# Tidy-up of the run-count tensor, unused names and unused return values across the hybrid SSD/MLA/MoE block kernel

A Trainium2 kernel in raw Bass, reviewed for correctness before it was run.

## The reference

~~~python
import math
import jax, jax.numpy as jnp
from jax import lax
import numpy as np
D_MODEL = 1024
BATCH = 1
SEQ = 256
DEPTH = 1
CHUNK = 64
EPS = 1e-6
SSD_D_INNER = D_MODEL
SSD_HEAD_DIM = 64
SSD_HEADS = SSD_D_INNER // SSD_HEAD_DIM
SSD_GROUPS = 2
SSD_HEADS_PER_GROUP = SSD_HEADS // SSD_GROUPS
SSD_STATE = 128
SSD_CONV = 4
SSD_CONV_DIM = SSD_D_INNER + 2 * SSD_GROUPS * SSD_STATE
MLA_HEADS = 8
MLA_Q_RANK = 384
MLA_KV_RANK = 256
MLA_NOPE = 128
MLA_ROPE = 64
MLA_QK_DIM = MLA_NOPE + MLA_ROPE
MLA_V = 128
ROPE_BASE = 10000.0
Q_BLOCK = 128
N_EXPERTS = 32
TOP_K = 4
EXPERT_FF = D_MODEL
SWIGLU_ALPHA = 1.702
SWIGLU_LIMIT = 7.0
MOE_BLOCK = 128
N_BRANCHES = 2
OFF_XBC = SSD_D_INNER
OFF_DT = OFF_XBC + SSD_CONV_DIM
OFF_QLAT = OFF_DT + SSD_HEADS
OFF_KVLAT = OFF_QLAT + MLA_Q_RANK
OFF_KROPE = OFF_KVLAT + MLA_KV_RANK
OFF_GATE = OFF_KROPE + MLA_ROPE
IN_DIM = OFF_GATE + N_BRANCHES * D_MODEL
kernel_name = 'hybrid_ssd_mla_moe_block'
def rms_norm(x, gain):
    xf = x.astype(jnp.float32)
    y = xf * lax.rsqrt(jnp.mean(xf * xf, axis=-1, keepdims=True) + EPS)
    return y.astype(x.dtype) * gain
def rope_tables(seq):
    pos = jnp.arange(seq, dtype=jnp.float32)
    inv = ROPE_BASE ** (-jnp.arange(0, MLA_ROPE, 2, dtype=jnp.float32) / MLA_ROPE)
    ang = pos[:, None] * inv[None, :]
    return jnp.cos(ang), jnp.sin(ang)
def apply_rope(x, cos, sin):
    half = MLA_ROPE // 2
    x1, x2 = x[..., :half], x[..., half:]
    c = cos[None, :, None, :].astype(x.dtype)
    s = sin[None, :, None, :].astype(x.dtype)
    return jnp.concatenate([x1 * c - x2 * s, x2 * c + x1 * s], axis=-1)
def ssd_scan(x, dt, a, bm, cm):
    b, s = x.shape[0], x.shape[1]
    nc = s // CHUNK
    xc = x.reshape(b, nc, CHUNK, SSD_GROUPS, SSD_HEADS_PER_GROUP, SSD_HEAD_DIM)
    dtc = dt.reshape(b, nc, CHUNK, SSD_GROUPS, SSD_HEADS_PER_GROUP)
    xdt = xc * dtc[..., None]
    da = (dtc * a.reshape(SSD_GROUPS, SSD_HEADS_PER_GROUP)).transpose(0, 3, 4, 1, 2)
    bc = bm.reshape(b, nc, CHUNK, SSD_GROUPS, SSD_STATE)
    cc = cm.reshape(b, nc, CHUNK, SSD_GROUPS, SSD_STATE)
    a_cum = jnp.cumsum(da, axis=-1)
    seg = a_cum[..., :, None] - a_cum[..., None, :]
    tri = jnp.tril(jnp.ones((CHUNK, CHUNK), dtype=bool))
    lmat = jnp.exp(jnp.where(tri, seg, -jnp.inf))
    cb = jnp.einsum('bclgn,bcsgn->bgcls', cc, bc)
    y_diag = jnp.einsum('bgecls,bcsgep->bclgep', cb[:, :, None] * lmat, xdt)
    decay_states = jnp.exp(a_cum[..., -1:] - a_cum)
    states = jnp.einsum('bcsgn,bgecs,bcsgep->cbgepn', bc, decay_states, xdt)
    chunk_decay = jnp.moveaxis(jnp.exp(a_cum[..., -1]), -1, 0)
    def step(h, inp):
        st, dec = inp
        return dec[..., None, None] * h + st, h
    _, prev = lax.scan(step, jnp.zeros_like(states[0]), (states, chunk_decay))
    y_off = jnp.einsum('bclgn,cbgepn,bgecl->bclgep', cc, prev, jnp.exp(a_cum))
    return (y_diag + y_off).reshape(b, s, SSD_HEADS, SSD_HEAD_DIM)
def ssd_branch(z, xbc, dt_raw, conv_w, conv_b, dt_bias, a_log, d_skip, g_out):
    b, s, _ = xbc.shape
    xbc = lax.conv_general_dilated(
        xbc, conv_w[:, None, :].astype(xbc.dtype), window_strides=(1,),
        padding=[(SSD_CONV - 1, 0)], dimension_numbers=('NWC', 'WIO', 'NWC'),
        feature_group_count=SSD_CONV_DIM) + conv_b
    xbc = jax.nn.silu(xbc)
    xs = xbc[..., :SSD_D_INNER]
    bm = xbc[..., SSD_D_INNER:SSD_D_INNER + SSD_GROUPS * SSD_STATE]
    cm = xbc[..., SSD_D_INNER + SSD_GROUPS * SSD_STATE:]
    xh = xs.reshape(b, s, SSD_HEADS, SSD_HEAD_DIM).astype(jnp.float32)
    dt = jax.nn.softplus(dt_raw.astype(jnp.float32) + dt_bias.astype(jnp.float32))
    a = -jnp.exp(a_log.astype(jnp.float32))
    y = ssd_scan(xh, dt, a,
                 bm.reshape(b, s, SSD_GROUPS, SSD_STATE).astype(jnp.float32),
                 cm.reshape(b, s, SSD_GROUPS, SSD_STATE).astype(jnp.float32))
    y = y + d_skip.astype(jnp.float32)[:, None] * xh
    y = y.reshape(b, s, SSD_D_INNER).astype(z.dtype) * jax.nn.silu(z)
    y = rms_norm(y.reshape(b, s, SSD_GROUPS, SSD_D_INNER // SSD_GROUPS),
                 g_out.reshape(SSD_GROUPS, SSD_D_INNER // SSD_GROUPS))
    return y.reshape(b, s, SSD_D_INNER)
def mla_branch(q_lat, kv_lat, k_rope, g_q_lat, w_q_up, g_kv_lat, w_kv_up, g_qk_q, g_qk_k):
    b, s, _ = q_lat.shape
    q = (rms_norm(q_lat, g_q_lat) @ w_q_up).reshape(b, s, MLA_HEADS, MLA_QK_DIM)
    kv = (rms_norm(kv_lat, g_kv_lat) @ w_kv_up).reshape(b, s, MLA_HEADS, MLA_NOPE + MLA_V)
    k_nope, v = kv[..., :MLA_NOPE], kv[..., MLA_NOPE:]
    k = jnp.concatenate(
        [k_nope, jnp.broadcast_to(k_rope[:, :, None, :], (b, s, MLA_HEADS, MLA_ROPE))], axis=-1)
    q = rms_norm(q, g_qk_q)
    k = rms_norm(k, g_qk_k)
    cos, sin = rope_tables(s)
    q = jnp.concatenate([q[..., :MLA_NOPE], apply_rope(q[..., MLA_NOPE:], cos, sin)], axis=-1)
    k = jnp.concatenate([k[..., :MLA_NOPE], apply_rope(k[..., MLA_NOPE:], cos, sin)], axis=-1)
    q = q.transpose(0, 2, 1, 3)
    k = k.transpose(0, 2, 1, 3)
    v = v.transpose(0, 2, 1, 3)
    scale = MLA_QK_DIM ** -0.5
    chunk_id = jnp.arange(s) // CHUNK
    outs = []
    for j in range(s // Q_BLOCK):
        lo, hi = j * Q_BLOCK, (j + 1) * Q_BLOCK
        sc = jnp.einsum('bhqd,bhkd->bhqk', q[:, :, lo:hi], k[:, :, :hi]).astype(jnp.float32) * scale
        mask = chunk_id[:hi][None, :] <= chunk_id[lo:hi][:, None]
        p = jax.nn.softmax(jnp.where(mask, sc, -jnp.inf), axis=-1)
        outs.append(jnp.einsum('bhqk,bhkd->bhqd', p.astype(v.dtype), v[:, :, :hi]))
    o = jnp.concatenate(outs, axis=2)
    return o.transpose(0, 2, 1, 3).reshape(b, s, MLA_HEADS * MLA_V)
def moe(h, w_router, b_router, w_gate_up, b_gate_up, w_down, b_down):
    t, d = h.shape
    logits = (h @ w_router + b_router).astype(jnp.float32)
    top_vals, top_idx = lax.top_k(logits, TOP_K)
    gates = jax.nn.softmax(top_vals, axis=-1).astype(h.dtype)
    n_assign = t * TOP_K
    flat_e = top_idx.reshape(-1)
    order = jnp.argsort(flat_e)
    sorted_e = flat_e[order]
    tok = order // TOP_K
    gates_sorted = gates.reshape(-1)[order]
    counts = jnp.bincount(flat_e, length=N_EXPERTS)
    padded = ((counts + MOE_BLOCK - 1) // MOE_BLOCK) * MOE_BLOCK
    pad_end = jnp.cumsum(padded)
    pad_start = pad_end - padded
    start = jnp.cumsum(counts) - counts
    dest = pad_start[sorted_e] + (jnp.arange(n_assign) - start[sorted_e])
    n_blocks = -(-n_assign // MOE_BLOCK) + N_EXPERTS
    rows = n_blocks * MOE_BLOCK
    xs = jnp.zeros((rows, d), h.dtype).at[dest].set(h[tok])
    block_e = jnp.minimum(
        jnp.searchsorted(pad_end, jnp.arange(n_blocks) * MOE_BLOCK, side='right'), N_EXPERTS - 1)
    def expert_block(args):
        xb, e = args
        gu = xb @ w_gate_up[e] + b_gate_up[e]
        glu = jnp.minimum(gu[..., :EXPERT_FF], SWIGLU_LIMIT)
        lin = jnp.clip(gu[..., EXPERT_FF:], -SWIGLU_LIMIT, SWIGLU_LIMIT)
        act = glu * jax.nn.sigmoid(SWIGLU_ALPHA * glu) * (lin + 1.0)
        return act @ w_down[e] + b_down[e]
    ys = lax.map(expert_block, (xs.reshape(n_blocks, MOE_BLOCK, d), block_e)).reshape(rows, d)
    y_assign = ys[dest] * gates_sorted[:, None]
    return jax.ops.segment_sum(y_assign, tok, num_segments=t)
def setup_inputs(seed: int = 0) -> dict:
    key = jax.random.key(seed)
    ks = jax.random.split(key, 32)
    f32 = jnp.float32
    L = DEPTH
    def normal(k, shape, fan_in):
        return jax.random.normal(k, shape, f32) * fan_in ** -0.5
    def gain(k, shape):
        return 1.0 + 0.1 * jax.random.normal(k, shape, f32)
    def bias(k, shape):
        return 0.01 * jax.random.normal(k, shape, f32)
    dt0 = jnp.exp(jax.random.uniform(ks[5], (L, SSD_HEADS), f32, math.log(1e-3), math.log(1e-1)))
    return {
        'x': jax.random.normal(ks[0], (BATCH, SEQ, D_MODEL), f32),
        'g_mix': gain(ks[1], (L, D_MODEL)),
        'w_in': normal(ks[2], (L, D_MODEL, IN_DIM), D_MODEL),
        'conv_w': normal(ks[3], (L, SSD_CONV, SSD_CONV_DIM), SSD_CONV),
        'conv_b': bias(ks[4], (L, SSD_CONV_DIM)),
        'dt_bias': dt0 + jnp.log(-jnp.expm1(-dt0)),
        'a_log': jnp.log(jax.random.uniform(ks[6], (L, SSD_HEADS), f32, 1.0, 16.0)),
        'd_skip': gain(ks[7], (L, SSD_HEADS)),
        'g_ssd_out': gain(ks[8], (L, SSD_D_INNER)),
        'w_ssd_out': normal(ks[9], (L, SSD_D_INNER, D_MODEL), SSD_D_INNER),
        'g_q_lat': gain(ks[10], (L, MLA_Q_RANK)),
        'w_q_up': normal(ks[11], (L, MLA_Q_RANK, MLA_HEADS * MLA_QK_DIM), MLA_Q_RANK),
        'g_kv_lat': gain(ks[12], (L, MLA_KV_RANK)),
        'w_kv_up': normal(ks[13], (L, MLA_KV_RANK, MLA_HEADS * (MLA_NOPE + MLA_V)), MLA_KV_RANK),
        'g_qk_q': gain(ks[14], (L, MLA_QK_DIM)),
        'g_qk_k': gain(ks[15], (L, MLA_QK_DIM)),
        'w_mla_out': normal(ks[16], (L, MLA_HEADS * MLA_V, D_MODEL), MLA_HEADS * MLA_V),
        'w_o': normal(ks[17], (L, D_MODEL, D_MODEL), D_MODEL),
        'g_ffn': gain(ks[18], (L, D_MODEL)),
        'w_router': normal(ks[19], (L, D_MODEL, N_EXPERTS), D_MODEL),
        'b_router': bias(ks[20], (L, N_EXPERTS)),
        'w_gate_up': normal(ks[21], (L, N_EXPERTS, D_MODEL, 2 * EXPERT_FF), D_MODEL),
        'b_gate_up': bias(ks[22], (L, N_EXPERTS, 2 * EXPERT_FF)),
        'w_down': normal(ks[23], (L, N_EXPERTS, EXPERT_FF, D_MODEL), EXPERT_FF),
        'b_down': bias(ks[24], (L, N_EXPERTS, D_MODEL)),
    }
def reference(x, g_mix, w_in, conv_w, conv_b, dt_bias, a_log, d_skip, g_ssd_out, w_ssd_out,
              g_q_lat, w_q_up, g_kv_lat, w_kv_up, g_qk_q, g_qk_k, w_mla_out, w_o,
              g_ffn, w_router, b_router, w_gate_up, b_gate_up, w_down, b_down):
    b, s, d = x.shape
    for l in range(DEPTH):
        h = rms_norm(x, g_mix[l])
        proj = h @ w_in[l]
        z = proj[..., :OFF_XBC]
        xbc = proj[..., OFF_XBC:OFF_DT]
        dt_raw = proj[..., OFF_DT:OFF_QLAT]
        q_lat = proj[..., OFF_QLAT:OFF_KVLAT]
        kv_lat = proj[..., OFF_KVLAT:OFF_KROPE]
        k_rope = proj[..., OFF_KROPE:OFF_GATE]
        gate_logits = proj[..., OFF_GATE:]
        y_ssd = ssd_branch(z, xbc, dt_raw, conv_w[l], conv_b[l], dt_bias[l], a_log[l],
                           d_skip[l], g_ssd_out[l]) @ w_ssd_out[l]
        y_mla = mla_branch(q_lat, kv_lat, k_rope, g_q_lat[l], w_q_up[l], g_kv_lat[l],
                           w_kv_up[l], g_qk_q[l], g_qk_k[l]) @ w_mla_out[l]
        g = jax.nn.sigmoid(gate_logits.astype(jnp.float32)).astype(x.dtype)
        merged = g[..., :d] * y_ssd + g[..., d:] * y_mla
        x = x + merged @ w_o[l]
        h2 = rms_norm(x, g_ffn[l]).reshape(b * s, d)
        x = x + moe(h2, w_router[l], b_router[l], w_gate_up[l], b_gate_up[l],
                    w_down[l], b_down[l]).reshape(b, s, d)
    return x
_drawn_inputs = setup_inputs
def setup_inputs(seed=0):
    import zlib
    import numpy as np
    out = dict(_drawn_inputs(seed))
    spreads = {}
    factors = {'conv_b': 3.867, 'b_gate_up': 8.0, 'b_down': 8.0}
    for name, (base, spread) in spreads.items():
        noise = np.random.default_rng([zlib.crc32(name.encode()), seed]).standard_normal(out[name].shape)
        drawn = base * np.exp(spread * noise) if base else spread * noise
        out[name] = __import__('jax').numpy.asarray(drawn.astype(out[name].dtype))
    for name, factor in factors.items():
        out[name] = (out[name] * factor).astype(out[name].dtype)
    return out
~~~

## The kernel before

This version passed the check below.

Parts that the change does not touch are left out, as marked.

~~~python
from contextlib import ExitStack
import numpy as np
import concourse.bass as bass
from concourse import mybir
F32 = mybir.dt.float32
F32R = mybir.dt.float32r
BF16 = mybir.dt.bfloat16
I32 = mybir.dt.int32
U32 = mybir.dt.uint32
ALU = mybir.AluOpType
ACT = mybir.ActivationFunctionType
AX = mybir.AxisListType
P = 128
D = 1024
TOKENS = 256
TT = TOKENS // P
KD = D // P
EPS = 1e-6
HEADS = 16
HD = 64
GROUPS = 2
HG = HEADS // GROUPS
STATE = 128
CONV = 4
XBC = D + 2 * GROUPS * STATE
XC = XBC // P
OFF_XBC = D
OFF_DT = OFF_XBC + XBC
AH = 8
QR, KVR = 384, 256
NOPE, ROPE, VD = 128, 64, 128
QK = NOPE + ROPE
OFF_Q = OFF_DT + HEADS
OFF_KV = OFF_Q + QR
OFF_KR = OFF_KV + KVR
OFF_GATE = OFF_KR + ROPE
CA = HEADS + QR
CB_ = KVR + ROPE
LAT = CA + CB_
SCALE = QK ** -0.5
CHUNK = 64
EXPERTS = 32
TOPK = 4
FF = D
CAP = 64
PASSES = TOKENS // CAP
ARENA = 32964
GE = 4
NG = EXPERTS // GE
ALPHA, LIMIT = 1.702, 7.0
NEG = -1e30
SLOT = 2048
RAW = 6
RING = 8
HIGHS = 4
EJ = 12
HALF = 4
POOL_PLACES = (2, 8)
DVE_PLACES = tuple(j for j in range(EJ) if j not in POOL_PLACES)
POOL_FIRST = sum(j in POOL_PLACES for j in range(6, 10))
DVE_FIRST = HALF - POOL_FIRST
FRONT_SLOTS = (
    [("w_in", k, 4, OFF_DT, CA, "lat1") for k in (0, 4)] + [("w_in", k, 4, OFF_KV, CB_, "lat3") for k in (0, 4)]
    + [("w_in", k, 4, OFF_XBC + 512 * s, 512, f"xbc{2 * s + 1}") for s in range(3) for k in (0, 4)]
    + [("w_in", k, 4, 512 * s, 512, f"z{2 * s + 1}") for s in range(2) for k in (0, 4)]
    + [("w_q_up", 0, 3, 512 * s, 512, f"qup{2 * s + 1}") for s in range(3)]
    + [("w_kv_up", 0, 2, 1024 * s, 1024, f"kvup{4 * s + 3}") for s in range(2)]
    + [("w_in", k, 4, OFF_GATE + 512 * s, 512, f"gate{2 * s + 1}") for s in range(4) for k in (0, 4)]
    + [("w_ssd_out", k, 4, 512 * s, 512, f"ssdout{2 * s + 1}") for s in range(2) for k in (0, 4)]
    + [("w_mla_out", k, 4, 512 * s, 512, f"mlaout{2 * s + 1}") for s in range(2) for k in (0, 4)]
    + [("w_o", k, 4, 512 * s, 512, f"wo{2 * s + 1}") for s in range(2) for k in (0, 4)])
NF = len(FRONT_SLOTS)
PRODUCTS = (
    [(f"hT{n}", "dve") for n in range(4)]
    + [(f"lat{n}", "act") for n in range(4)]
    + [(f"xbc{n}", "act") for n in range(6)]
    + [(f"z{n}", "act") for n in range(4)]
    + [(f"latT{n}", "dve") for n in range(4)]
    + [(f"qup{n}", "act") for n in range(6)]
    + [(f"kvup{n}", "act") for n in range(8)]
    + [(f"gate{n}", "act") for n in range(6)]
    + [(f"xsT{n}", "act") for n in range(4)]
# ... lines 83 to 97 left out
INDEX = {name: n for n, (name, _) in enumerate(PRODUCTS)}
ORDINAL = {name: sum(e == engine for _, e in PRODUCTS[:n]) for n, (name, engine) in enumerate(PRODUCTS)}
SCORES = [(0, 0, 4), (0, 1, 4), (1, 0, 2), (1, 1, 2), (1, 4, 2), (1, 5, 2)]
def build(nc, x, w_in, w_q_up, w_kv_up, w_ssd_out, w_mla_out, w_o, w_router, w_gate_up, w_down,
# ... lines 102 to 105 left out
    with ExitStack() as ctx:
        def sb(name, shape, dt=F32, where=ctx):
            return where.enter_context(nc.sbuf_tensor(name, shape, dt))
        def sem(name):
            return ctx.enter_context(nc.semaphore(name))
# ... lines 111 to 147 left out
        topi = sb("topi", [P, TT, 8], U32)
        topf = sb("topf", [P, TT, 8])
        tg = sb("tg", [P, TT, 8])
        picked = sb("picked", [P, TT, EXPERTS])
        pickedb = sb("pickedb", [P, TT, EXPERTS], BF16)
        gates = sb("gates", [P, TT, EXPERTS + GE])
        gatesT = sb("gatesT", [EXPERTS, TOKENS])
        pos = sb("pos", [P, TT, PASSES * EXPERTS + GE])
        load = sb("load", [P, 4])
        loadi = sb("loadi", [P, 2], I32)
        front = ExitStack()
        arena = sb("arena", [P, ARENA], F32, front)
        at = [0]
        def carve(n, start=None):
            a = at[0] if start is None else start
            if start is None:
                at[0] += n
            return arena[:, a:a + n], a
        hT_, hT_at = carve(2048)
# ... lines 167 to 173 left out
        A_, A = carve(8228)
# ... lines 175 to 177 left out
        assert at[0] <= ARENA
        hT = hT_.rearrange("p (k t) -> p k t", k=KD)
        yT, oT = hT, hT
        lat = lat_.rearrange("p (t n) -> p t n", t=TT)
        qr = lat[:, :, HEADS:HEADS + AH * ROPE]
        xc = xc_.rearrange("p (c t) -> p c t", c=XC)
        qb = q_.rearrange("p (t h n) -> p t h n", t=TT, h=AH)
        kv = kv_.rearrange("p (t h n) -> p t h n", t=TT, h=AH)
        gate = gate_.rearrange("p (t n) -> p t n", t=TT)
        zs = zs_.rearrange("p (t n) -> p t n", t=TT)
        mT = zs_.rearrange("p (k t) -> p k t", k=KD)
        cb = cb_.rearrange("p (n l) -> p n l", n=4)
        xn = carve(2048, A)[0].rearrange("p (t n) -> p t n", t=TT)
        PADW = TOKENS + CONV - 1
        xbcp = carve(XC * PADW, A + 2048)[0].rearrange("p (c t) -> p c t", c=XC)
        conv = carve(XC * TOKENS, A + 2048 + XC * PADW)[0].rearrange("p (c t) -> p c t", c=XC)
        latent_T = carve(1280, A)[0].rearrange("p (k t) -> p k t", k=5)
        xs = carve(2048, A)[0].rearrange("p (t n) -> p t n", t=TT)
        xdt = carve(2048, A + 2048)[0].rearrange("p (t n) -> p t n", t=TT)
# ... lines 197 to 235 left out
        ps = [ctx.enter_context(nc.psum_tensor(f"bank{n}", [P, 512], F32)) for n in range(2)]
        ps2 = ctx.enter_context(nc.psum_tensor("bank23", [P, 2, 512], F32))
        psy = ctx.enter_context(nc.psum_tensor("bank45", [P, 2, 512], F32))
        pst = ctx.enter_context(nc.psum_tensor("bank6", [P, 512], F32))
        psm = ctx.enter_context(nc.psum_tensor("bank7", [P, 512], F32))
        banks = [ps[0][:, :], ps[1][:, :], ps2[:, 0, :], ps2[:, 1, :], psy[:, 0, :], psy[:, 1, :],
                 pst[:, :], psm[:, :]]
        def bank(name):
            return banks[INDEX[name] % 8]
        def sc_bank(p, last=False):
            return (ps[0], ps[1], psm, pst if last else psm)[p][:, :]
        x_in = [sem(f"x_in{t}") for t in range(TT)]
# ... lines 248 to 275 left out
        sq_read = sem("sq_read")
        qk_ms = sem("qk_ms")
        qk_rt = sem("qk_rt")
        qk_inv = sem("qk_inv")
        q_done = sem("q_done")
        k_done = sem("k_done")
        decay_done = sem("decay_done")
        xdt_done = sem("xdt_done")
        mmat_done = sem("mmat_done")
        prev_done = sem("prev_done")
        xskip_done = sem("xskip_done")
        yz_done = sem("yz_done")
        y_sq = sem("y_sq")
        y_ms = sem("y_ms")
        y_rt = sem("y_rt")
        yn_done = sem("yn_done")
        max_done = sem("max_done")
        prob_done = sem("prob_done")
        merged = sem("merged")
# ... lines 295 to 302 left out
        gates_done = sem("gates_done")
        routed = sem("routed")
        w_free = sem("w_free")
        lo_done = sem("lo_done_dve")
# ... lines 307 to 335 left out
        def front_slot(n):
            _, _, kk, _, cols, _ = FRONT_SLOTS[n]
            return raw[:, n % RAW, 0:kk * cols].rearrange("p (k n) -> p k n", k=kk)
        def nth(i, j, last=False):
            return HALF + EJ * i + j - (HALF if last else 0) if i >= 0 else j - 6
        def ring_slot(n):
# ... lines 342 to 354 left out
        def _(sp_):
            for t in range(TT):
                sp_.dma_start(resid[:, t, :], x[P * t:P * t + P, :]).then_inc(x_in[t], 16)
            for n, (name, k0, kk, c0, cols, _) in enumerate(FRONT_SLOTS):
                if n >= RAW:
                    sp_.wait_ge(filled, INDEX[FRONT_SLOTS[n - RAW][5]] + 1)
                src = weights[name].rearrange("(k p) n -> p k n", p=P)[:, k0:k0 + kk, c0:c0 + cols]
                sp_.dma_start(front_slot(n), src).then_inc(raw_in[n % RAW], 16)
            def load_slot(e, n):
                i, j = (n - HALF) // EJ, (n - HALF) % EJ
# ... lines 365 to 372 left out
                else:
                    src = w_down[e + i, j - 4 if j < 6 else j - 8]
                sp_.dma_start(ring_slot(n), src).then_inc(raw_in[n % RING], 16)
            def next_of(e):
                return 0 if isinstance(e, int) and e == EXPERTS - GE else e + GE
            def rest_of_group(G, e, ns=range(RING, HALF + GE * EJ)):
                for n in ns:
                    sp_.wait_ge(w_free, G * (GE * EJ) + n + 1)
                    load_slot(e, n)
            def start_of_group(G, e):
                for n in range(HALF, RING):
                    sp_.wait_ge(w_free, G * (GE * EJ) + n + 1)
                    load_slot(e, n)
            sp_.wait_ge(filled, INDEX["wo3"] + 1)
            for n in range(RING):
                load_slot(0, n)
            sp_.wait_ge(routed, 1)
            runs = sp_.value_load(loadi[0:1, 1:2], min_val=0, max_val=PASSES * EXPERTS)
            with sp_.Fori(0, PASSES) as b:
                with sp_.If(runs > b * EXPERTS):
                    with sp_.Fori(0, NG - 1) as g:
                        rest_of_group(b * NG + g, g * GE)
                        start_of_group(b * NG + g + 1, g * GE + GE)
                    G, e, skipped = b * NG + NG - 1, EXPERTS - GE, nth(GE - 1, 6)
                    rest_of_group(G, e, range(RING, skipped))
                    with sp_.If(runs > b * EXPERTS + EXPERTS):
                        rest_of_group(G, e, range(skipped, HALF + GE * EJ))
                        start_of_group(b * NG + NG, 0)
                    with sp_.Else():
                        for j in (10, 11):
                            n = nth(GE - 1, j, last=True)
                            sp_.wait_ge(w_free, G * (GE * EJ) + n + 1)
                            sp_.dma_start(ring_slot(n), w_down[EXPERTS - 1, j - 8]).then_inc(raw_in[n % RING], 16)
            for t in range(TT):
                sp_.wait_ge(y_added, runs * 2 + 2 * t + 2)
                sp_.dma_start(out[P * t:P * t + P, :], resid[:, t, :]).then_inc(stored, 16)
            sp_.wait_ge(stored, 16 * TT)
        @block.gpsimd
        def _(pool):
# ... lines 412 to 510 left out
                                   ALU.subtract).then_inc(lo_done_pool, 1)
            pool.wait_ge(w_free, RING)
            for j in POOL_PLACES:
                if j in range(6, 10):
                    low_part(0, -1, j)
            pool.memset(giveT[:, :, :], 0.0).then_inc(zeroed, 1)
            pool.wait_ge(filled, INDEX["logitsT"] + 1)
            pool.memset(ysb[:, :, :], 0.0).then_inc(zeroed, 1)
            pool.wait_ge(routed, 1)
            runs = pool.value_load(loadi[0:1, 1:2], min_val=0, max_val=PASSES * EXPERTS)
            localise(0, 0)
            pool.wait_ge(posl_done, 1)
            for i in range(GE):
                give_gates(i)
            def turn(G, i, g, last=False):
                if i == 0:
                    pool.wait_ge(x_filled, G * KD + KD)
                    pool.wait_ge(give_ready, G * GE + GE)
                low_part(G, i, POOL_PLACES[0])
# ... lines 530 to 538 left out
            with pool.Fori(0, PASSES) as b:
                with pool.If(runs > b * EXPERTS):
                    with pool.Fori(0, NG) as g:
                        G = b * NG + g
                        for i in range(GE - 1):
                            turn(G, i, g)
                        with pool.If(runs > G * GE + GE):
                            turn(G, GE - 1, g)
                        with pool.Else():
                            turn(G, GE - 1, g, last=True)
        @block.scalar
        def _(act):
# ... lines 551 to 574 left out
            for n in range(4):
                t, part = n % 2, n // 2
                src = product(act, f"lat{n}")
                a, cols = (0, CA) if part == 0 else (CA, CB_)
                act.activation(lat[:, t, a:a + cols], src[:, 0:cols], ACT.Copy).then_inc(emptied["act"], 1)
            act.wait_ge(emptied["act"], ORDINAL["lat3"] + 1)
            act.wait_ge(xn_done, TT)
# ... lines 582 to 608 left out
            for n in range(6):
                t, s = n % 2, n // 2
                act.activation(qb[:, t].rearrange("p h n -> p (h n)")[:, 512 * s:512 * s + 512],
                               product(act, f"qup{n}"), ACT.Copy).then_inc(emptied["act"], 1)
            for n in range(8):
                t, s = n % 2, n // 2
                act.activation(kv[:, t].rearrange("p h n -> p (h n)")[:, 512 * s:512 * s + 512],
                               product(act, f"kvup{n}"), ACT.Copy).then_inc(emptied["act"], 1)
            act.wait_ge(qk_ms, 1)
            act.activation(qkstat[:, :, :, :], qkstat[:, :, :, :], ACT.Sqrt).then_inc(qk_rt, 1)
# ... lines 619 to 684 left out
            for n in range(4):
                t, h = n % 2, n // 2
                src = product(act, f"mT{n}").rearrange("p (k t) -> p k t", k=4)
                act.activation(mT[:, 4 * h:4 * h + 4, P * t:P * t + P], src, ACT.Copy).then_inc(emptied["act"], 1)
            def gathered(k, G, gather_bank=psm):
                act.wait_ge(x_filled, G * KD + k + 1)
# ... lines 691 to 694 left out
                ins.then_inc(x_out, 1)
            def high_part(G, i, j, last=False):
                n = nth(i, j, last)
                before = sum(1 for m in range(NF) if m % RAW == n % RING)
# ... lines 699 to 707 left out
            def sigmoid(G, i, hf):
                act.wait_ge(glu_done, G * (2 * GE) + 2 * i + hf + 1)
                act.activation(sg[:, :, :], gu[:, 0:4, :], ACT.Sigmoid, scale=ALPHA).then_inc(sig_done, 1)
            def outputs_out(E, i, last=False):
                act.wait_ge(w_free, E * EJ + (0 if last else HALF) + RING)
                act.activation(ysb[:, (i - 1) % 2, :].rearrange("p (a n) -> p a n", a=2), psy[:, :, :],
                               ACT.Copy).then_inc(y_out, 1)
            want_sqrt()
            for t in range(TT):
                act.wait_ge(emptied["dve"], ORDINAL[f"wo{2 + t}"] + 1)
                act.activation(h2[:, t, :], resid[:, t, :], ACT.Square, accum_out=stat[:, 20 + t:21 + t]).then_inc(x2_sq, 1)
            act.wait_ge(x2_ms, 1)
# ... lines 720 to 724 left out
            for j in range(6, 10):
                high_part(0, -1, j)
            act.wait_ge(top_done, 2)
            for t in range(TT):
                act.activation(tg[:, t, 0:4], top[:, t, 0:4], ACT.Exp, bias=tg[:, t, 4:5],
                               accum_out=tg[:, t, 5:6]).then_inc(top_exp, 1)
            for k in range(KD):
                gathered(k, 0, (psm, pst)[k % 2])
            act.wait_ge(routed, 1)
            runs = act.value_load(loadi[0:1, 1:2], min_val=0, max_val=PASSES * EXPERTS)
            def turn(G, i, last=False):
                E = G * GE + i
                gathers = i == GE - 1 and not last
                high_part(G, i, 0)
                sums_out(G, i, 0)
                for j in (1, 2, 3):
                    high_part(G, i, j)
                act.wait_ge(g_filled, E + 1)
                act.activation(giveT[:, i, :], psm[:, 0:TOKENS], ACT.Copy).then_inc(g_out, 1)
# ... lines 744 to 779 left out
            with act.Fori(0, PASSES) as b:
                with act.If(runs > b * EXPERTS):
                    with act.Fori(0, NG) as g:
                        G = b * NG + g
# ... lines 784 to 791 left out
        def _(dve):
# ... lines 793 to 814 left out
            dve.wait_ge(emptied["act"], ORDINAL["lat3"] + 1)
            dve.tensor_tensor(sp[:, 1, :, :], lat[:, :, 0:HEADS], vec16[:, 0, :].unsqueeze(1).to_broadcast([P, TT, HEADS]),
                              ALU.add).then_inc(dt_raw, 1)
            dve.wait_ge(lat_sq, 3 * TT)
# ... lines 819 to 822 left out
            for t in range(TT):
                dve.tensor_scalar(lat[:, t, HEADS:CA], lat[:, t, HEADS:CA], stat[:, 8 + t:9 + t], None, ALU.mult).then_inc(lat_done, 1)
                dve.tensor_scalar(lat[:, t, CA:CA + KVR], lat[:, t, CA:CA + KVR], stat[:, 10 + t:11 + t], None, ALU.mult).then_inc(lat_done, 1)
            dve.wait_ge(dt_exp, 2)
            e_, u_, l_, d_, s_ = (sp[:, n, :, :] for n in (2, 3, 4, 5, 6))
# ... lines 828 to 841 left out
            for c in range(XC):
                dve.wait_ge(emptied["act"], ORDINAL[f"xbc{c // 2}"] + 1)
                settle(dve.tensor_scalar(conv[:, c, :], xbcp[:, c, 0:TOKENS], cw[:, c, 0:1], cbias[:, c:c + 1], ALU.mult, ALU.add))
                for w in range(1, CONV):
                    ins = dve.scalar_tensor_tensor(out=conv[:, c, :], in0=xbcp[:, c, w:w + TOKENS], scalar=cw[:, c, w:w + 1],
                                                   in1=conv[:, c, :], op0=ALU.mult, op1=ALU.add)
                    if w < CONV - 1:
                        settle(ins)
                ins.then_inc(conv_done, 1)
            latT = latent_T
            for n in range(4):
                t, part = n % 2, n // 2
                k0, kk = (0, 3) if part == 0 else (3, 2)
                src = product(dve, f"latT{n}")[:, 0:kk * P].rearrange("p (k t) -> p k t", k=kk)
                dve.tensor_tensor(latT[:, k0:k0 + kk, P * t:P * t + P], src,
                                  glat[:, k0:k0 + kk].unsqueeze(2).to_broadcast([P, kk, P]),
                                  ALU.mult).then_inc(emptied["dve"], 1)
            for n in range(4):
                which, t = n // 2, n % 2
                width = QK if which == 0 else NOPE
                dve.wait_ge(sq_ready, n + 1)
                dve.tensor_reduce(qkstat[:, which, t, :], sq[:, 0:AH * width].rearrange("p (h n) -> p h n", h=AH),
                                  AX.X, ALU.add).then_inc(sq_read, 1)
            dve.wait_ge(sq_read, 4)
# ... lines 866 to 957 left out
            def heads_out(n):
                j, h0, hs = SCORES[n]
                src = product(dve, f"O{n}")[:, 0:hs * P].rearrange("p (h q) -> p h q", h=hs)
                dve.tensor_copy(oT[:, h0:h0 + 2 * hs - 1:2, P * j:P * j + P], src).then_inc(emptied["dve"], 1)
            for name, _ in PRODUCTS[INDEX["S0"]:INDEX["O5"] + 1]:
                n = int(name[-1])
# ... lines 964 to 970 left out
            for n in range(4):
# ... lines 972 to 975 left out
                dve.tensor_tensor(gcols, src, gcols, ALU.mult).then_inc(emptied["dve"], 1)
                dve.wait_ge(emptied["dve"], ORDINAL[f"mlaout{n}"] + 1)
                dve.tensor_tensor(y[:, t, cols], y[:, t, cols], gcols, ALU.add).then_inc(merged, 1)
            for n in range(4):
# ... lines 980 to 995 left out
            for t in range(TT):
                settle(dve.tensor_copy(h2hi[:, t, :], h2[:, t, :]))
                dve.tensor_tensor(h2lo[:, t, :], h2[:, t, :], h2hi[:, t, :].bitcast(F32), ALU.subtract).then_inc(h2_split, 1)
            def low_part(G, i, j, last=False):
                n = nth(i, j, last)
                dve.wait_ge(hi_done, G * (GE * EJ) + n + 1)
# ... lines 1002 to 1019 left out
            settle(dve.scalar_tensor_tensor(out=picked[:, :, :], in0=rank, scalar=1.0, in1=picked[:, :, :], op0=ALU.add, op1=ALU.mult))
            dve.tensor_reduce(load[:, 0:1], src[:, TT * EXPERTS:(TT + 1) * EXPERTS], AX.X, ALU.max).then_inc(emptied["dve"], 1)
            slots = slot_no[:, 0:CAP].unsqueeze(1).to_broadcast([P, GE, CAP])
            for b in range(PASSES):
                settle(dve.tensor_scalar(pos[:, :, EXPERTS * b:EXPERTS * b + EXPERTS], picked[:, :, :], -1.0 - CAP * b, None, ALU.add))
                if b == 0:
                    for t in range(TT):
                        ins = dve.tensor_tensor(pick[:, t, :].rearrange("p (i s) -> p i s", i=GE), slots,
                                                pos[:, t, 0:GE].unsqueeze(2).to_broadcast([P, GE, CAP]), ALU.is_equal)
                    ins.then_inc(pick_ready, 1)
# ... lines 1030 to 1037 left out
            dve.wait_ge(gates_done, 1)
            dve.memset(pos[:, :, PASSES * EXPERTS:], -1.0)
            dve.tensor_copy(gates[:, :, EXPERTS:EXPERTS + GE], gates[:, :, 0:GE])
            dve.wait_ge(emptied["dve"], ORDINAL["rank"] + 1)
            settle(dve.tensor_scalar(load[:, 1:2], load[:, 0:1], float(CAP), float(EXPERTS), ALU.is_gt, ALU.mult))
            settle(dve.tensor_scalar(load[:, 2:3], load[:, 0:1], 2.0 * CAP, float(EXPERTS), ALU.is_gt, ALU.mult))
            settle(dve.tensor_scalar(load[:, 3:4], load[:, 0:1], 3.0 * CAP, float(EXPERTS), ALU.is_gt, ALU.mult))
            settle(dve.tensor_tensor(load[:, 1:2], load[:, 1:2], load[:, 2:3], ALU.add))
            settle(dve.scalar_tensor_tensor(out=load[:, 1:2], in0=load[:, 1:2], scalar=float(EXPERTS), in1=load[:, 3:4], op0=ALU.add, op1=ALU.add))
            dve.tensor_copy(loadi[:, :], load[:, 0:2]).then_inc(routed, 1)
            dve.tensor_copy(gatesT[:, :], product(dve, "gatesT")[0:EXPERTS, 0:TOKENS]).then_inc(emptied["dve"], 1)
            low_part(0, -1, 9)
            dve.wait_ge(emptied["dve"], ORDINAL["gatesT"] + 1)
            dve.memset(psy[:, :, :], 0.0).then_inc(zeroed, 1)
            dve.wait_ge(routed, 1)
            runs = dve.value_load(loadi[0:1, 1:2], min_val=0, max_val=PASSES * EXPERTS)
            def glu_begin(G, i, hf, g):
                n = G * (2 * GE) + 2 * i + hf + 1
                dve.wait_ge(t_filled, n)
                bias = bgu[:, bass.ds(g * GE + i, 1), 8 * hf:8 * hf + 8].rearrange("p e c -> p (e c)")
                bias = bias.unsqueeze(2).to_broadcast([P, 8, CAP])
                dve.tensor_tensor(gu[:, :, :], pst[:, :].rearrange("p (c s) -> p c s", c=8),
                                  bias, ALU.add).then_inc(t_read, 1)
                dve.wait_ge(t_read, n + 1)
                dve.tensor_scalar(gu[:, 0:4, :], gu[:, 0:4, :], LIMIT, None, ALU.min).then_inc(glu_done, 1)
                dve.tensor_scalar(lin[:, :, :], gu[:, 4:8, :], LIMIT, -LIMIT, ALU.min, ALU.max).then_inc(lin_done, 1)
            def glu_end(G, i, hf):
# ... lines 1065 to 1075 left out
                dve.tensor_tensor(actT[:, ks, CAP:P], af[:, :, :], actT[:, ks, 0:CAP].bitcast(F32),
                                  ALU.subtract).then_inc(act_ready, 1)
            def add_scattered(before, p, last=False):
                t, s = p // 2, p % 2
                cols = slice(512 * s, 512 * s + 512)
                dve.wait_ge(sc_filled, before + 1)
                dve.tensor_tensor(resid[:, t, cols], sc_bank(p, last), resid[:, t, cols], ALU.add).then_inc(y_added, 1)
            def turn(G, i, g, last=False):
                E = G * GE + i
# ... lines 1085 to 1100 left out
            with dve.Fori(0, PASSES) as b:
                with dve.If(runs > b * EXPERTS):
                    with dve.Fori(0, NG) as g:
                        G = b * NG + g
                        for i in range(GE - 1):
                            turn(G, i, g)
                        with dve.If(runs > G * GE + GE):
                            turn(G, GE - 1, g)
                        with dve.Else():
                            turn(G, GE - 1, g, last=True)
            for p in range(4):
                add_scattered(runs * 2 + p, p, last=True)
        @block.tensor
        def _(pe):
# ... lines 1115 to 1123 left out
            for n in range(4):
                t, h = n % 2, n // 2
                pe.wait_ge(xn_done, t + 1)
                o = begin(f"hT{n}")
                for k in range(4):
                    kk = 4 * h + k
                    ins = pe.transpose(o[:, P * k:P * k + P], xn[:, t, P * kk:P * kk + P], ident[:, :])
                ins.then_inc(filled, 1)
            pe.wait_ge(emptied["dve"], ORDINAL["hT3"] + 1)
            def tokens_product(name, src, t, slots, c0, width, release_slots=False):
                o = begin(name)
                total = sum(FRONT_SLOTS[s][2] for s in slots)
                k = 0
                for s in slots:
                    landed(s)
                    for kk in range(FRONT_SLOTS[s][2]):
                        ins = pe.matmul(o[:, 0:width], src[:, k, P * t:P * t + P],
                                        front_slot(s)[:, kk, c0:c0 + width], start=(k == 0), stop=(k == total - 1))
                        k += 1
                ins.then_inc(filled, 1)
                return ins
            slot = 0
            for part, width in ((0, CA), (1, CB_)):
                for t in range(TT):
                    ins = tokens_product(f"lat{2 * part + t}", hT, t, (slot, slot + 1), 0, width)
                slot += 2
            for s in range(3):
                for half in range(2):
                    n = 2 * s + half
                    o = begin(f"xbc{n}")
                    for c in range(2):
                        for k in range(KD):
                            sl = slot + k // 4
                            if c == 0:
                                landed(sl)
                            cc = P * (2 * half + c)
                            ins = pe.matmul(o[:, TOKENS * c:TOKENS * c + TOKENS], front_slot(sl)[:, k % 4, cc:cc + P],
                                            hT[:, k, :], start=(k == 0), stop=(k == KD - 1))
                    ins.then_inc(filled, 1)
                slot += 2
            for s in range(2):
                for t in range(TT):
                    ins = tokens_product(f"z{2 * s + t}", hT, t, (slot, slot + 1), 0, 512)
                slot += 2
            pe.wait_ge(lat_done, 2 * TT)
            for n in range(4):
                t, part = n % 2, n // 2
                c0, kk = (HEADS, 3) if part == 0 else (CA, 2)
                o = begin(f"latT{n}")
                for k in range(kk):
                    ins = pe.transpose(o[:, P * k:P * k + P], lat[:, t, c0 + P * k:c0 + P * k + P], ident[:, :])
                ins.then_inc(filled, 1)
            pe.wait_ge(emptied["dve"], ORDINAL["latT3"] + 1)
            latT = latent_T
            for s in range(3):
                for t in range(TT):
                    ins = tokens_product(f"qup{2 * s + t}", latT[:, 0:3], t, (slot,), 0, 512)
                slot += 1
            for s in range(4):
                for t in range(TT):
                    ins = tokens_product(f"kvup{2 * s + t}", latT[:, 3:5], t, (slot,), 512 * (s % 2), 512)
                if s % 2:
                    slot += 1
            def gate_products(s, slot):
                for t in range(TT):
                    tokens_product(f"gate{2 * s + t}", hT, t, (slot, slot + 1), 0, 512)
            for s in range(3):
                gate_products(s, slot)
                slot += 2
            pe.wait_ge(silu_done, 3)
            for n in range(4):
# ... lines 1195 to 1290 left out
            def scores(n):
# ... lines 1292 to 1295 left out
                for hh in range(hs):
                    h = h0 + 2 * hh
                    a = keys * hh
                    half = slice(64 * (h % 2), 64 * (h % 2) + 64)
                    pe.matmul(o[:, a:a + keys], qT[:, h, qs], kT[:, h, 0:keys], start=True, stop=False)
                    pe.matmul(o[:, a:a + keys], qrT[half, h // 2, qs], krT[half, h // 2, 0:keys], start=False, stop=False)
                    ins = pe.matmul(o[:, a:a + keys], identb[:, :], amask[:, 2 * P - keys:2 * P], start=False, stop=True)
                ins.then_inc(filled, 1)
            def turn_probs(n):
# ... lines 1305 to 1316 left out
                        a = P * ((j + 1) * hh + kt)
                        ins = pe.matmul(o[:, P * hh:P * hh + P], kv[:, kt, h0 + 2 * hh, NOPE:NOPE + VD],
                                        probT[:, n % 3, a:a + P], start=(kt == 0), stop=(kt == j))
                ins.then_inc(filled, 1)
            for name, _ in PRODUCTS[INDEX["S0"]:INDEX["O5"] + 1]:
                {"S": scores, "P": turn_probs, "O": values, "s": ssd_projection}[name[0]](int(name[-1]))
            pe.wait_ge(emptied["dve"], ORDINAL["O5"] + 1)
            for s in range(2):
                for t in range(TT):
                    ins = tokens_product(f"mlaout{2 * s + t}", oT, t, (slot, slot + 1), 0, 512)
                slot += 2
            for n in range(4):
                t, h = n % 2, n // 2
                pe.wait_ge(merged, n + 1)
                o = begin(f"mT{n}")
                for k in range(4):
                    kk = 4 * h + k
                    ins = pe.transpose(o[:, P * k:P * k + P], y[:, t, P * kk:P * kk + P], ident[:, :])
                ins.then_inc(filled, 1)
            pe.wait_ge(emptied["act"], ORDINAL["mT3"] + 1)
            for s in range(2):
                for t in range(TT):
                    ins = tokens_product(f"wo{2 * s + t}", mT, t, (slot, slot + 1), 0, 512)
                slot += 2
            assert slot == NF
            for n in range(4):
                t, h = n % 2, n // 2
                pe.wait_ge(h2_done, t + 1)
                o = begin(f"h2T{n}")
                for k in range(4):
                    kk = 4 * h + k
                    ins = pe.transpose(o[:, P * k:P * k + P], h2[:, t, P * kk:P * kk + P], ident[:, :])
                ins.then_inc(filled, 1)
            pe.wait_ge(emptied["act"], ORDINAL["h2T3"] + 1)
# ... lines 1351 to 1363 left out
            pe.matmul(o[:, 0:EXPERTS], strictb[:, :], pickedb[:, 0, :], start=True, stop=True)
            pe.matmul(o[:, EXPERTS:2 * EXPERTS], onesb[:, :], pickedb[:, 0, :], start=True, stop=False)
            pe.matmul(o[:, EXPERTS:2 * EXPERTS], strictb[:, :], pickedb[:, 1, :], start=False, stop=True)
            pe.matmul(o[:, 2 * EXPERTS:3 * EXPERTS], onesb[:, :], pickedb[:, 0, :], start=True, stop=False)
            pe.matmul(o[:, 2 * EXPERTS:3 * EXPERTS], onesb[:, :], pickedb[:, 1, :], start=False, stop=True).then_inc(filled, 1)
            def gather(k, to=psm):
                for part, src in enumerate((h2hi, h2lo)):
                    for t in range(TT):
                        ins = pe.matmul(to[:, 256 * part:256 * part + 256], src[:, t, P * k:P * k + P], pick[:, t, :],
                                        start=(t == 0), stop=(t == TT - 1))
                ins.then_inc(x_filled, 1)
            def split_landed(G, i, j, last=False):
                if j in POOL_PLACES:
                    pe.wait_ge(lo_done_pool, low_order(POOL_PLACES, POOL_FIRST, G, i, j))
# ... lines 1378 to 1387 left out
            def first_half_slot(G, i, j):
# ... lines 1389 to 1395 left out
                ins.then_inc(w_free, 1)
            def down_slot(G, i, j, last=False):
                split_landed(G, i, j, last)
                n = nth(i, j, last)
# ... lines 1400 to 1425 left out
            def scatter_last(p, m):
                t, s = p // 2, p % 2
                cols = slice(512 * s, 512 * s + 512)
                if m == 0:
                    pe.matmul(sc_bank(p, last=True), gatesT[:, P * t:P * t + P], bdown[:, cols], start=True, stop=False)
                ins = pe.matmul(sc_bank(p, last=True), giveT[:, GE - 2 + m, P * t:P * t + P], ysb[:, m, cols],
                                start=False, stop=(m == 1))
                if m == 1:
                    ins.then_inc(sc_filled, 1)
# ... lines 1435 to 1439 left out
                if j == 8:
                    pe.wait_ge(gates_done, 1)
                    o = begin("gatesT")
                    for t in range(TT):
                        ins = pe.transpose(o[0:EXPERTS, P * t:P * t + P], gates[:, t, 0:EXPERTS], ident[:, :])
                    ins.then_inc(filled, 1)
                first_half_slot(0, -1, j)
            pe.wait_ge(emptied["dve"], ORDINAL["gatesT"] + 1)
            pe.wait_ge(x_out, KD)
            runs = pe.value_load(loadi[0:1, 1:2], min_val=0, max_val=PASSES * EXPERTS)
            def turn(G, i, last=False):
                E = G * GE + i
                if i % 2:
                    pe.wait_ge(y_added, 2 * E + 2)
                turn_gates(E, i)
                for j in range(4):
                    split_landed(G, i, j)
                    for k in (2 * j, 2 * j + 1):
                        ins = gate_up_chunk(i, nth(i, j), k, 1)
# ... lines 1459 to 1497 left out
            with pe.Fori(0, PASSES) as b:
                with pe.If(runs > b * EXPERTS):
                    with pe.Fori(0, NG) as g:
                        G = b * NG + g
# ... lines 1502 to 1505 left out
                        with pe.Else():
                            turn(G, GE - 1, last=True)
            pe.wait_ge(y_out, runs + 1)
            for p in range(4):
                scatter_last(p, 1)
def kernel(x, g_mix, w_in, conv_w, conv_b, dt_bias, a_log, d_skip, g_ssd_out, w_ssd_out, g_q_lat, w_q_up,
# ... lines 1512 to 1543 left out
    for name, a in host.items():
        a = np.ascontiguousarray(a)
        arrays[f"in_{name}"] = a
        args[name] = nc.dram_tensor(f"in_{name}", a.shape, mybir.dt.from_np(a.dtype), kind="ExternalInput").ap()
    out = nc.dram_tensor("out_x", (TOKENS, D), F32, kind="ExternalOutput").ap()
# ... lines 1549 to 1552 left out
~~~

## The change

The change cleans up the kernel without altering what it computes. The two-column integer tensor `loadi`, of which only column 1 was ever loaded, becomes a one-column tensor `runs_int` that holds just the run count every engine loads. Names that no longer serve a purpose go: the constant `FF`, the semaphore `prev_done`, the parameter `release_slots`, the alias `latT`, and the unused results bound from `tokens_product`.

~~~diff
--- before.py
+++ after.py
@@ -40,9 +40,8 @@
 SCALE = QK ** -0.5
 CHUNK = 64
 EXPERTS = 32
 TOPK = 4
-FF = D
 CAP = 64
 PASSES = TOKENS // CAP
 ARENA = 32964
 GE = 4
@@ -153,9 +152,9 @@
         gates = sb("gates", [P, TT, EXPERTS + GE])
         gatesT = sb("gatesT", [EXPERTS, TOKENS])
         pos = sb("pos", [P, TT, PASSES * EXPERTS + GE])
         load = sb("load", [P, 4])
-        loadi = sb("loadi", [P, 2], I32)
+        runs_int = sb("runs_int", [P, 1], I32)
         front = ExitStack()
         arena = sb("arena", [P, ARENA], F32, front)
         at = [0]
         def carve(n, start=None):
@@ -281,9 +280,8 @@
         k_done = sem("k_done")
         decay_done = sem("decay_done")
         xdt_done = sem("xdt_done")
         mmat_done = sem("mmat_done")
-        prev_done = sem("prev_done")
         xskip_done = sem("xskip_done")
         yz_done = sem("yz_done")
         y_sq = sem("y_sq")
         y_ms = sem("y_ms")
@@ -386,9 +384,9 @@
             sp_.wait_ge(filled, INDEX["wo3"] + 1)
             for n in range(RING):
                 load_slot(0, n)
             sp_.wait_ge(routed, 1)
-            runs = sp_.value_load(loadi[0:1, 1:2], min_val=0, max_val=PASSES * EXPERTS)
+            runs = sp_.value_load(runs_int[0:1, 0:1], min_val=0, max_val=PASSES * EXPERTS)
             with sp_.Fori(0, PASSES) as b:
                 with sp_.If(runs > b * EXPERTS):
                     with sp_.Fori(0, NG - 1) as g:
                         rest_of_group(b * NG + g, g * GE)
@@ -516,9 +514,9 @@
             pool.memset(giveT[:, :, :], 0.0).then_inc(zeroed, 1)
             pool.wait_ge(filled, INDEX["logitsT"] + 1)
             pool.memset(ysb[:, :, :], 0.0).then_inc(zeroed, 1)
             pool.wait_ge(routed, 1)
-            runs = pool.value_load(loadi[0:1, 1:2], min_val=0, max_val=PASSES * EXPERTS)
+            runs = pool.value_load(runs_int[0:1, 0:1], min_val=0, max_val=PASSES * EXPERTS)
             localise(0, 0)
             pool.wait_ge(posl_done, 1)
             for i in range(GE):
                 give_gates(i)
@@ -730,9 +728,9 @@
                                accum_out=tg[:, t, 5:6]).then_inc(top_exp, 1)
             for k in range(KD):
                 gathered(k, 0, (psm, pst)[k % 2])
             act.wait_ge(routed, 1)
-            runs = act.value_load(loadi[0:1, 1:2], min_val=0, max_val=PASSES * EXPERTS)
+            runs = act.value_load(runs_int[0:1, 0:1], min_val=0, max_val=PASSES * EXPERTS)
             def turn(G, i, last=False):
                 E = G * GE + i
                 gathers = i == GE - 1 and not last
                 high_part(G, i, 0)
@@ -847,14 +845,13 @@
                                                    in1=conv[:, c, :], op0=ALU.mult, op1=ALU.add)
                     if w < CONV - 1:
                         settle(ins)
                 ins.then_inc(conv_done, 1)
-            latT = latent_T
             for n in range(4):
                 t, part = n % 2, n // 2
                 k0, kk = (0, 3) if part == 0 else (3, 2)
                 src = product(dve, f"latT{n}")[:, 0:kk * P].rearrange("p (k t) -> p k t", k=kk)
-                dve.tensor_tensor(latT[:, k0:k0 + kk, P * t:P * t + P], src,
+                dve.tensor_tensor(latent_T[:, k0:k0 + kk, P * t:P * t + P], src,
                                   glat[:, k0:k0 + kk].unsqueeze(2).to_broadcast([P, kk, P]),
                                   ALU.mult).then_inc(emptied["dve"], 1)
             for n in range(4):
                 which, t = n // 2, n % 2
@@ -1043,15 +1040,15 @@
             settle(dve.tensor_scalar(load[:, 2:3], load[:, 0:1], 2.0 * CAP, float(EXPERTS), ALU.is_gt, ALU.mult))
             settle(dve.tensor_scalar(load[:, 3:4], load[:, 0:1], 3.0 * CAP, float(EXPERTS), ALU.is_gt, ALU.mult))
             settle(dve.tensor_tensor(load[:, 1:2], load[:, 1:2], load[:, 2:3], ALU.add))
             settle(dve.scalar_tensor_tensor(out=load[:, 1:2], in0=load[:, 1:2], scalar=float(EXPERTS), in1=load[:, 3:4], op0=ALU.add, op1=ALU.add))
-            dve.tensor_copy(loadi[:, :], load[:, 0:2]).then_inc(routed, 1)
+            dve.tensor_copy(runs_int[:, :], load[:, 1:2]).then_inc(routed, 1)
             dve.tensor_copy(gatesT[:, :], product(dve, "gatesT")[0:EXPERTS, 0:TOKENS]).then_inc(emptied["dve"], 1)
             low_part(0, -1, 9)
             dve.wait_ge(emptied["dve"], ORDINAL["gatesT"] + 1)
             dve.memset(psy[:, :, :], 0.0).then_inc(zeroed, 1)
             dve.wait_ge(routed, 1)
-            runs = dve.value_load(loadi[0:1, 1:2], min_val=0, max_val=PASSES * EXPERTS)
+            runs = dve.value_load(runs_int[0:1, 0:1], min_val=0, max_val=PASSES * EXPERTS)
             def glu_begin(G, i, hf, g):
                 n = G * (2 * GE) + 2 * i + hf + 1
                 dve.wait_ge(t_filled, n)
                 bias = bgu[:, bass.ds(g * GE + i, 1), 8 * hf:8 * hf + 8].rearrange("p e c -> p (e c)")
@@ -1129,9 +1126,9 @@
                     kk = 4 * h + k
                     ins = pe.transpose(o[:, P * k:P * k + P], xn[:, t, P * kk:P * kk + P], ident[:, :])
                 ins.then_inc(filled, 1)
             pe.wait_ge(emptied["dve"], ORDINAL["hT3"] + 1)
-            def tokens_product(name, src, t, slots, c0, width, release_slots=False):
+            def tokens_product(name, src, t, slots, c0, width):
                 o = begin(name)
                 total = sum(FRONT_SLOTS[s][2] for s in slots)
                 k = 0
                 for s in slots:
@@ -1144,9 +1141,9 @@
                 return ins
             slot = 0
             for part, width in ((0, CA), (1, CB_)):
                 for t in range(TT):
-                    ins = tokens_product(f"lat{2 * part + t}", hT, t, (slot, slot + 1), 0, width)
+                    tokens_product(f"lat{2 * part + t}", hT, t, (slot, slot + 1), 0, width)
                 slot += 2
             for s in range(3):
                 for half in range(2):
                     n = 2 * s + half
@@ -1162,9 +1159,9 @@
                     ins.then_inc(filled, 1)
                 slot += 2
             for s in range(2):
                 for t in range(TT):
-                    ins = tokens_product(f"z{2 * s + t}", hT, t, (slot, slot + 1), 0, 512)
+                    tokens_product(f"z{2 * s + t}", hT, t, (slot, slot + 1), 0, 512)
                 slot += 2
             pe.wait_ge(lat_done, 2 * TT)
             for n in range(4):
                 t, part = n % 2, n // 2
@@ -1173,16 +1170,15 @@
                 for k in range(kk):
                     ins = pe.transpose(o[:, P * k:P * k + P], lat[:, t, c0 + P * k:c0 + P * k + P], ident[:, :])
                 ins.then_inc(filled, 1)
             pe.wait_ge(emptied["dve"], ORDINAL["latT3"] + 1)
-            latT = latent_T
             for s in range(3):
                 for t in range(TT):
-                    ins = tokens_product(f"qup{2 * s + t}", latT[:, 0:3], t, (slot,), 0, 512)
+                    tokens_product(f"qup{2 * s + t}", latent_T[:, 0:3], t, (slot,), 0, 512)
                 slot += 1
             for s in range(4):
                 for t in range(TT):
-                    ins = tokens_product(f"kvup{2 * s + t}", latT[:, 3:5], t, (slot,), 512 * (s % 2), 512)
+                    tokens_product(f"kvup{2 * s + t}", latent_T[:, 3:5], t, (slot,), 512 * (s % 2), 512)
                 if s % 2:
                     slot += 1
             def gate_products(s, slot):
                 for t in range(TT):
@@ -1322,9 +1318,9 @@
                 {"S": scores, "P": turn_probs, "O": values, "s": ssd_projection}[name[0]](int(name[-1]))
             pe.wait_ge(emptied["dve"], ORDINAL["O5"] + 1)
             for s in range(2):
                 for t in range(TT):
-                    ins = tokens_product(f"mlaout{2 * s + t}", oT, t, (slot, slot + 1), 0, 512)
+                    tokens_product(f"mlaout{2 * s + t}", oT, t, (slot, slot + 1), 0, 512)
                 slot += 2
             for n in range(4):
                 t, h = n % 2, n // 2
                 pe.wait_ge(merged, n + 1)
@@ -1335,9 +1331,9 @@
                 ins.then_inc(filled, 1)
             pe.wait_ge(emptied["act"], ORDINAL["mT3"] + 1)
             for s in range(2):
                 for t in range(TT):
-                    ins = tokens_product(f"wo{2 * s + t}", mT, t, (slot, slot + 1), 0, 512)
+                    tokens_product(f"wo{2 * s + t}", mT, t, (slot, slot + 1), 0, 512)
                 slot += 2
             assert slot == NF
             for n in range(4):
                 t, h = n % 2, n // 2
@@ -1445,9 +1441,9 @@
                     ins.then_inc(filled, 1)
                 first_half_slot(0, -1, j)
             pe.wait_ge(emptied["dve"], ORDINAL["gatesT"] + 1)
             pe.wait_ge(x_out, KD)
-            runs = pe.value_load(loadi[0:1, 1:2], min_val=0, max_val=PASSES * EXPERTS)
+            runs = pe.value_load(runs_int[0:1, 0:1], min_val=0, max_val=PASSES * EXPERTS)
             def turn(G, i, last=False):
                 E = G * GE + i
                 if i % 2:
                     pe.wait_ge(y_added, 2 * E + 2)
~~~

## The check

The check is the build for the chip, then a run in the instruction-level simulator with its race detector on. The run must end, and the outputs must be finite and agree with the reference within bounds. The ways it can end:

A. it passes
B. a data race: two accesses to the same memory (SBUF, PSUM or DRAM) that nothing orders, a PSUM bank conflict among them
C. a semaphore race: a wait that different increments can meet, or an increment or clear that is not ordered with a wait and can change what the wait sees
D. deadlock or hang: instructions wait on each other for ever, whether the build finds the cycle, the simulator stops, or the run times out
E. NaN or inf turns up in an output or on the way
F. wrong values: finite, but they differ from the reference by more than the check allows
G. a read of memory that was never written or still holds another tile's data, or an access out of bounds
H. the build refuses the kernel: no space, an operand or instruction that the hardware rules do not allow, or a check of the builder such as low-precision accumulation
I. the chip stops the program with an error

## The review, before the run

The riskiest edit is the run count, because five engines branch on it.

**Value.** `load[:, 1:2]` is built by three `is_gt` operations times 32, then an add, then the `scalar_tensor_tensor` that adds 32 and `load[:, 3:4]`. With a maximum load of 50 it is 32. With 70 it is 64, with 130 it is 96, and above 192 it is 128. All are exact in fp32 and inside `max_val=PASSES * EXPERTS` = 128. The old copy moved columns 0 and 1 and the loads read `loadi[0:1, 1:2]`. The new copy moves `load[:, 1:2]` and the loads read `runs_int[0:1, 0:1]`. It is the same number, and both sides of the copy are `[P, 1]`. All five loads (SP, Pool, Activation, Vector, Tensor) were moved together, so no engine loads the old column index.

**Order into the copy.** The last write of `load[:, 1:2]` is wrapped in `settle`, as are the earlier ones, so the copy has the same ordered producer as before. It no longer reads column 0, which removes a dependency and adds none.

**Order out of the copy.** `.then_inc(routed, 1)` stays on the copy. SP, Pool, Activation and Vector each have `wait_ge(routed, 1)` before the load. The Tensor engine has no such wait in the lines shown. It waits for `emptied["dve"]` at `ORDINAL["gatesT"] + 1`, which is incremented by the Vector instruction directly behind the copy. That chain is unchanged from the version that passed, and so are the counts. A one-element copy followed by the `gatesT` copy gives the same order on one in-order queue. This is the least direct ordering near the edit.

**Uninitialised reads.** The copy writes all 128 partitions of the only column, and the loads read partition 0, column 0. Nothing is left unwritten, and the slice is in bounds.

**Space and addresses.** The tensor shrinks from 8 to 4 bytes per partition, so capacity cannot become a problem. If the allocator packs without padding, `arena` and later tensors move by 4 bytes. The Trainium skill's "SBUF — State Buffer" page requires a start at a multiple of the element size, and 4-byte elements still satisfy that. Views carved from the arena use offsets relative to it, so their overlaps keep their relations.

**Semaphores.** Removing `prev_done` only frees one. If no instruction incremented or waited on it, every other count is unchanged. No `then_inc` or `wait_ge` in the diff gains or loses an increment.

**`tokens_product`.** The parameter `release_slots` is not read in the body. `ins.then_inc(filled, 1)` is inside the function, so dropping the caller's `ins =` loses no increment. After each edited loop the next use of `ins` that is shown is a fresh binding: the `xbc` matmul after `lat`, the `latT` transpose after `z`, the `mT` transpose after `mlaout`, and the `h2T` transpose after `wo`. After `kvup`, `gate_products` uses no `ins`, and the following loop starts in lines not shown.

**`latT`.** It was a plain alias of `latent_T`, and the shown uses in both engine functions were renamed. The product names such as `f"latT{n}"` are strings and rightly stay, since `INDEX` and `ORDINAL` are keyed by them.

**Least trusted place.** The doubt is the parts left out. A remaining use of `FF` in the host preparation, of `prev_done` in the SSD state code, of `latT` or `loadi`, or a call passing `release_slots`, would be a Python name or argument error at build time. In the shown code `FF` has no use; sizes are written with `D`, `KD` and literals. `prev_done` has neither an increment nor a wait in the shown lines. All five visible `loadi` loads and its one write were replaced. The edits look like a consistent sweep for dead names, which would have to cover the omitted lines too.

**Numerics.** No arithmetic changes anywhere, so the output should be identical to that of the passing version.

Chances: A 94%, B 1%, C 0.5%, D 0.5%, E 0.3%, F 0.7%, G 0.5%, H 2.3%, I 0.2%.

Forecast: A

## The result

The version passed the check.

## Why

**The run count.** This is the only edit that touches data. Before, `dve.tensor_copy(loadi[:, :], load[:, 0:2])` moved two columns and each engine loaded column 1. Now `dve.tensor_copy(runs_int[:, :], load[:, 1:2])` moves that column alone, and all five shown loads read `runs_int[0:1, 0:1]`. The number is the same.

For a largest expert load of 50 it is 32; for 130 it is 32 + 32 + 32 = 96; for 200 it is 128, which equals `max_val=PASSES * EXPERTS`. These integers are exact in fp32.

Two slips were close by. A load left at `[0:1, 1:2]` would index past a one-column tensor. A copy from `load[:, 0:1]` would give 50 where 32 is meant. The test `runs > b * EXPERTS` would then take a second pass, and waits such as `runs * 2 + 2 * t + 2` would no longer match the increments. Neither was run.

**Order around the copy.** The write of `load[:, 1:2]` before it is wrapped in `settle`, and the copy keeps `.then_inc(routed, 1)`. SP, Pool, Activation and Vector each wait with `wait_ge(routed, 1)` before their load. No other increment of `routed` is shown; if there is none in the left-out lines, losing this one in the rewrite would have left them waiting for ever.

The Tensor engine, in the lines shown, relies on `pe.wait_ge(emptied["dve"], ORDINAL["gatesT"] + 1)`. The Vector copy into `gatesT` that gives this increment comes directly after the run-count copy. That order is unchanged, and the race detector accepted both versions.

**The dropped `ins =` bindings.** `tokens_product` issues `ins.then_inc(filled, 1)` itself, so no count of `filled` moves. The slip to look for would have been a later line that used `ins` from one of these loops. `ins` was bound earlier by the `hT` transposes, so Python would raise no name error. In the shown code each later use has a fresh binding: the `xbc` matmuls, then the `latT`, `mT` and `h2T` transposes.

**Names.** `latT` was an alias of `latent_T`, and the shown uses in both engine functions were replaced. The strings such as `f"latT{n}"` had to stay because `INDEX` and `ORDINAL` are keyed by them. `release_slots` was never read in the body. A surviving use of `FF`, `prev_done` or `loadi` would have stopped the build as soon as Python reached it; the build finished.

**Not settled.** The run does not show which run count the inputs produced. Passes for `b` of 1 and above may therefore not have executed in the simulator. Nothing shows whether later tensors moved when the integer tensor shrank by 4 bytes per partition. The left-out lines are covered only by the pass itself.

## On a chip

The Trainium skill's "VectorE: DVE Perf Modes" page reports that a Vector instruction can read stale data from the one before it when no semaphore stands between them, so on a chip the run count depends on `settle` really waiting; its body is in lines left out. The Tensor engine's load rests, in the lines shown, on an increment from the Vector instruction after the copy rather than on `routed`. No chip run is shown for either version.

## The review in hindsight

The forecast was right. The deciding step was to follow the run count on both sides of the copy: same source column, same value for loads of 50, 70, 130 and above 192, and all five loads moved to column 0 together. The second was to note that `then_inc(filled, 1)` sits inside `tokens_product`, so the dropped bindings cost no increment.

The review placed its remaining doubt on names surviving in left-out lines, which is where a removal of names can fail, and gave the build error the largest share of the rest.

One gap is real but small. It listed fresh bindings of `ins` after each loop and left the loop after `kvup` open, yet it did not say what a miss would do. Because `ins` was already bound earlier in the same function, a stale use would not be a Python name error.

## What to carry to other kernels

When a tensor that carries a loop or branch count is narrowed, check the source slice, the destination shape and every engine's load index together, and confirm that the increment stayed on the new copy. When a call's result is no longer bound, check that the callee does its own semaphore increment and that no later line uses the old name. A Python variable bound earlier can hide such a slip from the build. Where one engine's load is ordered through a neighbouring instruction's semaphore, check that an edit does not change the order of the two instructions; a wait on the producing instruction's own increment is the direct form.
